# A change to a kernel

A Trainium2 kernel in Tile. Each change is traced through the code before it is run; then its result is given, and at the end why.

## The inputs

From the reference program:

~~~python
D_MODEL = 2048
BATCH = 1
SEQ = 256
DEPTH = 1
DEC_BATCH = 8
DEC_SEQ = 1
PAST_LEN = 2048
PAGE_SIZE = 128
MIX_WIDTH = D_MODEL
HEAD_DIM = 64
ATTN_WIDTH = MIX_WIDTH // 2
N_HEADS = ATTN_WIDTH // HEAD_DIM
N_KV_HEADS = max(1, N_HEADS // 8)
GRP = N_HEADS // N_KV_HEADS
WINDOW = 128
SSM_WIDTH = MIX_WIDTH - ATTN_WIDTH
SSM_CH_GROUP = 16
SSM_GROUPS = SSM_WIDTH // SSM_CH_GROUP
SSM_STATE = 64
D_FF = -(-8 * D_MODEL // (3 * 256)) * 256
PLE_DIM = 256
Q_WIDTH = N_HEADS * HEAD_DIM
KV_WIDTH = N_KV_HEADS * HEAD_DIM
IN_WIDTH = Q_WIDTH + 2 * KV_WIDTH + SSM_WIDTH
NORM_EPS = 1e-6
NEG_INF = -1e30
kernel_name = 'hymba_swa_sink_s5_decoder_step'
~~~

The reference program's inputs, by name, type and shape:

~~~text
x_prompt: float32 [1, 256, 2048]
x_sample: float32 [8, 1, 2048]
cache_k: float32 [1, 8, 128, 2, 64]
cache_v: float32 [1, 8, 128, 2, 64]
state_ssm_re: float32 [1, 8, 64, 64]
state_ssm_im: float32 [1, 8, 64, 64]
p_prompt: float32 [1, 1, 256, 256]
p_sample: float32 [1, 8, 1, 256]
g_pre_mix: float32 [1, 2048]
w_in: float32 [1, 2048, 2304]
attn_sinks: float32 [1, 16]
ssm_a_re: float32 [1, 64, 64]
ssm_a_im: float32 [1, 64, 64]
ssm_log_dt: float32 [1, 64]
ssm_b_re: float32 [1, 64, 64, 16]
ssm_b_im: float32 [1, 64, 64, 16]
ssm_c_re: float32 [1, 64, 16, 64]
ssm_c_im: float32 [1, 64, 16, 64]
ssm_d: float32 [1, 64, 16]
ssm_w_glu: float32 [1, 64, 16, 32]
g_attn_out: float32 [1, 1024]
g_ssm_out: float32 [1, 1024]
w_out: float32 [1, 2048, 2048]
g_post_mix: float32 [1, 2048]
g_pre_ffn: float32 [1, 2048]
w_gate_up: float32 [1, 2048, 11264]
w_down: float32 [1, 5632, 2048]
g_post_ffn: float32 [1, 2048]
w_ple_gate: float32 [1, 2048, 2048]
w_ple_proj: float32 [1, 256, 2048]
~~~

## The kernel

This version passes the check below. Parts that the changes do not touch are left out, as marked.

~~~python
import math
from contextlib import ExitStack
import numpy as np
import concourse.bass as bass
import concourse.tile as tile
from concourse import mybir
F32 = mybir.dt.float32
F32R = mybir.dt.float32r
I32 = mybir.dt.int32
ACTF = mybir.ActivationFunctionType
ALU = mybir.AluOpType
AX = mybir.AxisListType
P = 128
D = 2048
KD = D // P
T = 264
NP_ = 256
ND = 8
HD = 64
NH = 16
GRP = 8
DFF = 5632
KF = DFF // P
NGL = 32
EPS = 1e-6
LOOK = 2
NRAW = 4
NT2 = 1
NWARM = 14
NNAT = 6
PRIO = {"at": 2, "w": 3, "y": 3, "glu": 2, "x": 1, "g": 1, "set": 0, "xs": 3, "epi": 0, "nx": -1}
LEAD = [-1, 0.4, 8, 8]
ACC0, ACCU = 3, 10
RES = {"acc": ACC0, "bk": 8 - ACC0, "ws": 1, "yt": 1, "wt": 1, "X": 1, "sc": 1, "xt": 1, "ht": 1, "q": 2, "ut": 1, "ptt": 1, "sqa": 1, "gl": 1,
       "glu": 1, "sqo": 2, "io": 5, "gs": 2, "yo": 2, "sq": 2, "nrm": 1, "so": 2, "raw": NRAW, "wh": LOOK + 2, "wl": LOOK + 1}
def stream_plan():
    b = []
    def chunks(name, ms, nk):
        for m in ms:
            b.extend((name, m, k) for k in range(nk))
    def together(name, ms, nk):
        for k in range(nk):
            b.extend((name, m, k) for m in ms)
    together("in", [0, 4], 16)
    chunks("in", [1, 5, 2, 6, 3, 7, 8, 9] + list(range(10, 18)), 16)
    chunks("oa", range(16), 8)
    chunks("os", range(16), 8)
    chunks("pp", range(8), 2)
    together("gu", EARLY["gu"], 16)
    chunks("gu", [m for f in range(3, KF) for m in (f, KF + f) if m not in EARLY["gu"]], 16)
    chunks("dn", range(16), KF)
    chunks("pp", range(8, 16), 2)
    together("pg", EARLY["pg"], 16)
    chunks("pg", [m for m in range(16) if m not in EARLY["pg"]], 16)
    return [b[i:i + 8] for i in range(0, len(b), 8)]
EARLY = {"gu": (0, KF, 1, KF + 1, 2, KF + 2), "pg": (0, 1, 2, 3, 4, 5)}
UNITS = stream_plan()
NUNITS = len(UNITS)
NK = {"in": 16, "oa": 8, "os": 8, "pp": 2, "gu": 16, "dn": 44, "pg": 16}
class Pace:
    LAT = {"pe": 0.25, "dve": 0.22, "act": 0.24, "pool": 0.3, "sp": 0.0}
    def __init__(self):
        self.t = {"pe": 0.0, "dve": 0.0, "act": 0.0, "pool": 0.0, "sp": 0.0}
        self.link = 0.0
        self.table = None
        self.ev = {}
        self.tasks = []
        self.res = {n: [0.0] * c for n, c in RES.items()}
        self.cur = "pe"
    def use(self, eng, us):
        self.t[eng] += us
    def move(self, nbytes):
        self.t["sp"] += 0.5
        self.link = max(self.link, self.t["sp"] + 0.65) + nbytes / 350e3
    def sig(self, name, eng):
        self.ev[name] = self.link + 1.3 if eng == "sp" else self.t[eng] + self.LAT[eng]
    def rel(self, name, n=1):
        t = self.link + 1.3 if self.cur == "sp" else self.t[self.cur] + self.LAT[self.cur]
        self.res[name] = sorted(self.res[name] + [t] * n)
    def add(self, gen, ready=0.0, prio=5):
        task = {"g": gen, "ready": ready, "prio": prio, "n": len(self.tasks)}
        if self._advance(task):
            self.tasks.append(task)
    def _advance(self, task):
        try:
            r = next(task["g"])
        except StopIteration:
            return False
        eng, evs = r if isinstance(r, tuple) else (r, ())
        evs = [evs] if isinstance(evs, str) else list(evs)
        task["eng"], task["evs"] = eng, [e for e in evs if e[0] != "+"]
        task["res"] = [(n, int(c or 1)) for n, _, c in (e[1:].partition(":") for e in evs if e[0] == "+")]
        return True
    def run(self):
        while self.tasks:
            best = {}
            for task in self.tasks:
                if any(e not in self.ev for e in task["evs"]) or any(len(self.res[n]) < c for n, c in task["res"]):
                    continue
                eng = task["eng"]
                start = max([self.t[eng], task["ready"]] + [self.ev[e] for e in task["evs"]]
                            + [self.res[n][c - 1] for n, c in task["res"]])
                prio = task["prio"]
                key = (start, prio() if callable(prio) else prio)
                if eng not in best or key < best[eng][0]:
                    best[eng] = (key, task)
            if not best:
                raise RuntimeError("nothing can go on: " + str([(t["g"].__name__, t["eng"], t["evs"], t["res"]) for t in self.tasks]) + str(self.res))
            (start, _), task = min(best.values(), key=lambda b: b[0])
            eng = task["eng"]
            self.t[eng] = start
            for n, c in task["res"]:
                del self.res[n][:c]
            self.cur = eng
            more = self._advance(task)
            if more and task["eng"] == eng:
                task["ready"] = self.t[eng] + (0.13 if eng == "dve" else 0.0)
            else:
                task["ready"] = self.link + 1.3 if eng == "sp" else self.t[eng] + self.LAT[eng]
            if not more:
                self.tasks.remove(task)
def places(ap):
    i = np.array([ap.offset])
    for stride, n in ap.ap[1:]:
        i = (i[:, None] + stride * np.arange(n)[None]).reshape(-1)
    return i
def interleave(ops, issue=0.1, latency=0.13):
    writer, readers, deps = {}, {}, []
    for n, (_, args) in enumerate(ops):
        aps = [x for x in args if hasattr(x, "tensor")]
        d = set()
        for k, ap in enumerate(aps):
            t = ap.tensor.name
            w = writer.setdefault(t, np.full(2048, -1))
            i = places(ap)
            d.update(w[i].tolist())
            if k == 0:
                for m, j in readers.get(t, []):
                    if np.intersect1d(i, j).size:
                        d.add(m)
        for k, ap in enumerate(aps):
            if k:
                readers.setdefault(ap.tensor.name, []).append((n, places(ap)))
        writer[aps[0].tensor.name][places(aps[0])] = n
        deps.append(d - {-1, n})
    tail = [0.0] * len(ops)
    for n in reversed(range(len(ops))):
        for m in deps[n]:
            tail[m] = max(tail[m], tail[n] + issue + latency)
    order, end, t = [], {}, 0.0
    left = set(range(len(ops)))
    while left:
        ready = [(max([t] + [end[m] + latency for m in deps[n]]), -tail[n], n) for n in left if deps[n] <= end.keys()]
        t, _, n = min(ready)
        t += issue
        end[n] = t
        left.remove(n)
        order.append(ops[n][0])
    return order
def build(nc, tc, ctx, a):
    pace = Pace()
    V, S, G, PE, SP = nc.vector, nc.scalar, nc.gpsimd, nc.tensor, nc.sync
    def size(ap):
        n = 1
        for x in ap.shape[1:]:
            n *= x
        return n
    later = []
    def deferred(f):
        def g(*args):
            if later:
                later[-1].append((lambda: f(*args), args))
            else:
                f(*args)
        return g
    @deferred
    def tt(out, in0, in1, op):
        pace.use("dve", 0.065 + 1.042e-3 * size(out))
        V.tensor_tensor(out=out, in0=in0, in1=in1, op=op)
    def mul(out, in0, in1):
        tt(out, in0, in1, ALU.mult)
    def add(out, in0, in1):
        tt(out, in0, in1, ALU.add)
    def sub(out, in0, in1):
        tt(out, in0, in1, ALU.subtract)
    @deferred
    def stt(out, in0, scalar, in1, op0, op1):
        pace.use("dve", 0.07 + 1.042e-3 * size(out))
        V.scalar_tensor_tensor(out=out, in0=in0, scalar=scalar, in1=in1, op0=op0, op1=op1)
    @deferred
    def ts(out, in0, s1, op0, s2=None, op1=None):
        pace.use("dve", 0.07 + 1.042e-3 * size(out))
        if op1 is None:
            V.tensor_scalar(out=out, in0=in0, scalar1=s1, scalar2=None, op0=op0)
        else:
            V.tensor_scalar(out=out, in0=in0, scalar1=s1, scalar2=s2, op0=op0, op1=op1)
    @deferred
    def copy(out, in_):
        pace.use("dve", 0.065 + 0.52e-3 * size(out))
        V.tensor_copy(out=out, in_=in_)
    @deferred
    def recip(out, in_):
        pace.use("dve", 0.1)
        V.reciprocal(out=out, in_=in_)
    @deferred
    def fill(out, v):
        pace.use("dve", 0.1)
        V.memset(out, v)
    def pcopy(out, in_, scale=None):
        pace.use("pool", 0.1 + 1.0e-3 * size(out))
        if scale is None:
            G.tensor_copy(out=out, in_=in_)
        else:
            G.tensor_scalar(out=out, in0=in_, scalar1=scale, scalar2=None, op0=ALU.mult)
    def padd(out, in0, in1, op=ALU.add):
        pace.use("pool", 0.1 + 2.1e-3 * size(out))
        G.tensor_tensor(out=out, in0=in0, in1=in1, op=op)
    def act(out, in_, func=ACTF.Copy, **kw):
        own = {ACTF.Exp: 1, ACTF.Tanh: 1, ACTF.Gelu_apprx_tanh: 2, ACTF.Sigmoid: 3, ACTF.Silu: 4,
               ACTF.Abs_reciprocal_sqrt: 5}.get(func)
        if own and own != pace.table and not (func == ACTF.Tanh and pace.table in (1, 2, 3, 4)):
            pace.table = own
            pace.use("act", 1.28)
        pace.use("act", 0.07 + 0.833e-3 * size(out))
        S.activation(out=out, in_=in_, func=func, **kw)
    def mm(out, lhsT, rhs, cost, start=True, stop=True):
        pace.use("pe", cost)
        PE.matmul(out, lhsT, rhs, start=start, stop=stop)
    def tr(out, in_, ident):
        pace.use("pe", 0.11)
        PE.transpose(out, in_, ident)
    def dma(out, in_):
        n = 4.0
        for x in out.shape:
            n *= x
        pace.move(n)
        SP.dma_start(out=out, in_=in_)
    def r32(ap):
        return ap.bitcast(F32)
    const = ctx.enter_context(tc.tile_pool(name="const", bufs=1))
    big = ctx.enter_context(tc.tile_pool(name="big", bufs=1))
    raw_p = ctx.enter_context(tc.tile_pool(name="raw", bufs=NRAW))
    wh_p = ctx.enter_context(tc.tile_pool(name="wh", bufs=LOOK + 2))
    wl_p = ctx.enter_context(tc.tile_pool(name="wl", bufs=LOOK + 1))
    dram = ctx.enter_context(tc.tile_pool(name="dram", bufs=1, space=bass.MemoryType.DRAM))
    banks = ctx.enter_context(tc.tile_pool(name="banks", bufs=8, space=bass.MemoryType.PSUM))
    sm = ctx.enter_context(tc.tile_pool(name="sm", bufs=1))
    p1 = ExitStack()
    ph1 = p1.enter_context(tc.tile_pool(name="ph1", bufs=1))
    MID = {}
    def mid(shape, dt, tag, name, bufs=1):
        return MID["p"].tile(shape, dt, tag=tag, bufs=bufs, name=name)
    def bank(shape, name):
        return banks.tile(shape, F32, tag="bank", name=name)
    gains = const.tile([P, 80], F32, name="gains")
    hgss = const.tile([P, 8], F32, name="hgss")
    ident = const.tile([P, P], F32, name="ident")
    onesd = const.tile([P, P], F32, name="onesd")
    onesh = const.tile([P, P], F32, name="onesh")
    epst = const.tile([P, 1], F32, name="epst")
    spare = const.tile([P, 1], F32, name="spare")
    gpm, gat, gss = gains[:, 0:16], gains[:, 16:24], gains[:, 24:32]
    gpo, gpf, gff = gains[:, 32:48], gains[:, 48:64], gains[:, 64:80]
    raws, highs, lows = {}, {}, {}
    at = {"unit": 0}
    def w_load():
        for i in range(NUNITS):
            yield "sp", "+raw"
            raws[i] = raw_p.tile([P, 1024], F32, tag="raw", name="raw")
            if i == 0:
                for k in range(2):
                    dma(raws[i][:, 512 * k:512 * k + 512], a["w"][i][:, 512 * k:512 * k + 512])
                    pace.sig(f"raw0{k}", "sp")
                    if k == 0:
                        dma(sprm, a["sp"])
                        pace.sig("c_sp", "sp")
            else:
                dma(raws[i], a["w"][i])
            pace.ev[f"iss{i}"] = pace.t["sp"]
            pace.sig(f"raw{i}", "sp")
    def w_high():
        for i in range(NNAT, NUNITS):
            at["hi"] = i
            yield "act", [f"raw{i}", "+wh"]
            highs[i] = wh_p.tile([P, 1024], F32R, tag="wh", name="wh")
            act(highs[i], raws[i])
            pace.sig(f"wh{i}", "act")
    def w_low():
        for i in range(NNAT, NUNITS):
            at["lo"] = i
            yield "dve", [f"wh{i}", "+wl"]
            lows[i] = wl_p.tile([P, 1024], F32R, tag="wl", name="wl")
            sub(lows[i], raws.pop(i), r32(highs[i]))
            pace.rel("raw")
            pace.sig(f"wl{i}", "dve")
    def warm(func):
        act(spare, epst, func)
    def rstd(ssqs, ones, out, name, evs=()):
        yield "pe", ["+bk", "+nrm"]
        ps = bank([P, T], "ps_" + name)
        if len(ssqs) > 1:
            mm(ps, ones, ssqs[0], 0.45, stop=False)
            yield "pe", list(evs)
        mm(ps, ones, ssqs[-1]() if callable(ssqs[-1]) else ssqs[-1], 0.45, start=len(ssqs) == 1)
        yield "act"
        y0 = sm.tile([P, T], F32, tag="n_y0", name="n_y0")
        act(y0, ps, ACTF.Abs_reciprocal_sqrt, bias=epst)
        yield "dve"
        t1 = sm.tile([P, T], F32, tag="n_t1", name="n_t1")
        stt(t1, y0, -0.5, y0, ALU.mult, ALU.mult)
        stt(t1, ps, EPS, t1, ALU.add, ALU.mult)
        pace.rel("bk")
        stt(out, t1, 1.5, y0, ALU.add, ALU.mult)
        pace.rel("nrm")
    ops = {}
    XF = {}
    AH = {}
    R = {"in": ph1.tile([P, T], F32, tag="Rin", name="Rin")}
    R.update({n: sm.tile([P, T], F32, tag="R" + n, name="R" + n) for n in ("a", "s")})
    def prep_x():
        xt = big.tile([P, KD, T], F32, tag="X3", name="xt")
        XF["t"] = xt
        xr = big.tile([P, KD, T], F32, tag="X1", name="xr")
        XF["r"] = xr
        cuts = [0, 2, 4, 7, 10, 13, 16]
        for c, (k0, k1) in enumerate(zip(cuts, cuts[1:])):
            yield "sp", [f"iss{c - 1}"] if 0 < c < NRAW else []
            dma(xr[:, k0:k1, :], a["x"][:, k0:k1, :])
            pace.sig(f"xl{k0}", "sp")
            if c == 0:
                dma(gains, a["gains"])
                pace.sig("c_g", "sp")
            for k in range(k0, k1):
                pace.ev[f"xl{k}"] = pace.ev[f"xl{k0}"]
    def gain_x():
        for k in range(KD):
            yield "act", [f"xl{k}", "c_g"]
            if k == 0:
                ts(hgss, gss, 0.5, ALU.mult)
            act(XF["t"][:, k, :], XF["r"][:, k, :], scale=gpm[:, k:k + 1])
            pace.sig(f"x{k}", "act")
    def norm_x():
        ssq = ph1.tile([P, T], F32, tag="so", bufs=2, name="ssq_x")
        for k in range(KD):
            yield "act", [f"xl{k}", f"x{min(k, 1)}", "+sq"]
            xk = XF["r"][:, k, :]
            if k == 0:
                act(ssq, xk, ACTF.Square)
                pace.rel("sq")
            else:
                sq = ph1.tile([P, T], F32, tag="sq", bufs=2, name="sqx")
                act(sq, xk, ACTF.Square)
                yield "dve"
                add(ssq, ssq, sq)
                pace.rel("sq")
            pace.sig(f"xq{k}", "dve")
        yield from rstd([ssq], onesd, R["in"], "x")
        pace.sig("Rin", "dve")
    def split_x():
        yield "act", ["x15", "xq15"]
        xt = XF["t"]
        xa = big.tile([P, KD, T], F32R, tag="X1", name="xh")
        xb = big.tile([P, KD, T], F32R, tag="X2", name="xl")
        ops["in"] = (lambda k: xa[:, k, :], lambda k: xb[:, k, :])
        for k in range(KD):
            yield "act"
            act(xa[:, k, :], xt[:, k, :])
            yield "dve"
            sub(xb[:, k, :], xt[:, k, :], r32(xa[:, k, :]))
            pace.sig(f"xs{k}", "dve")
    def attn_start():
        yield "dve", ["xs15", "nat"]
        ah = big.tile([P, 16, T], F32R, tag="X3", name="aops")
        AH["t"] = ah
        ops["oa"] = (lambda k: ah[:, k, :], lambda k: ah[:, 8 + k, :])
        pace.sig("ah", "dve")
    def prep_p():
        yield "sp"
        pt = mid([P, 2, T], F32, "pt", "pt")
        dma(pt, a["p"])
        yield "act"
        pp = mid([P, 4, T], F32R, "ppo", "ppo")
        act(pp[:, 0:2, :], pt)
        yield "dve"
        sub(pp[:, 2:4, :], pt, r32(pp[:, 0:2, :]))
        ops["pp"] = (lambda k: pp[:, k, :], lambda k: pp[:, 2 + k, :])
        pace.sig("op_pp", "dve")
    kz = ph1.tile([P, 2, 256], F32, name="kz")
    vnat = ph1.tile([P, 2, P], F32, name="vnat")
    vself = ph1.tile([ND, P], F32, name="vself")
    ktd = ph1.tile([P, ND, 129], F32, name="ktd")
    vcd = ph1.tile([P, ND, P], F32, name="vcd")
    q32 = ph1.tile([P, ND, 32], F32, name="q32")
    dist = ph1.tile([P, 256], F32, name="dist")
    dbias = ph1.tile([P, 129], F32, name="dbias")
    hsc = ph1.tile([P, 9], F32, name="hsc")
    sinks = ph1.tile([P, 8, 4], F32, name="sinks")
    sinkd = ph1.tile([P, 2], F32, name="sinkd")
    dmask = ph1.tile([P, 2, 8], F32, name="dmask")
    ssq_a = ph1.tile([P, T], F32, name="ssq_a")
    ssq_s = sm.tile([P, T], F32, name="ssq_s")
    slopes = [2.0 ** (-8.0 * (h + 1) / NH) for h in range(NH)]
    def epi_k(ps):
        yield "dve", "Rin"
        for h in range(2):
            r = slice(64 * h, 64 * h + 64)
            mul(kz[r, h, :], ps[r, 0:256], R["in"][r, 0:256])
        mul(ktd[:, :, 128], ps[:, 256:264], R["in"][:, 256:264])
        pace.rel("acc")
        pace.sig("k", "dve")
        yield "sp"
        for h in range(2):
            r = slice(64 * h, 64 * h + 64)
            dma(a["o_k"][r, :], kz[r, h, 128:256])
        dma(a["o_kd"], ktd[:, :, 1:129])
        pace.sig("k_out", "sp")
    def epi_v(ps):
        yield "dve", "+q"
        vt = ph1.tile([P, T], F32, tag="q", bufs=2, name="vt")
        mul(vt, ps, R["in"])
        pace.rel("acc")
        yield "pe", "+bk"
        pv = bank([P, 3, P], "ps_v")
        for b in range(2):
            tr(pv[:, b, :], vt[:, 128 * b:128 * b + 128], ident)
        tr(pv[0:ND, 2, :], vt[:, 256:264], ident)
        pace.rel("q")
        yield "act"
        act(vnat, pv[:, 0:2, :])
        act(vself, pv[0:ND, 2, :])
        pace.rel("bk")
        pace.sig("v", "act")
        yield "sp"
        dma(a["o_v"], vnat[:, 1, :])
        ovd = a["o_vd"].rearrange("n r d -> r n d")
        dma(ovd[0:112], vcd[1:113, :, :])
        dma(ovd[112:127], vcd[113:128, :, :])
        dma(a["o_vd"][:, 127, :], vself)
        pace.sig("v_out", "sp")
    qt = {}
    def epi_q(ps, g):
        yield "dve", "+q"
        q = ph1.tile([P, T], F32, tag="q", bufs=2, name="q")
        qt[g] = q
        stt(q, ps, hsc[:, g:g + 1], R["in"], ALU.mult, ALU.mult)
        pace.rel("acc")
        yield "pool"
        for h in range(2):
            r = slice(64 * h, 64 * h + 64)
            pace.use("pool", 0.1)
            G.tensor_copy(out=q32[r, :, 8 * h + g], in_=q[r, 256:264])
        pace.sig(f"qd{g}", "pool")
        pace.sig(f"q{g}", "pool")
    def attn(g):
        yield "pe", [f"q{g}", "k", "v", "c_at"] + ([f"sfree{g - 1}"] if g else []) + ["+bk:2"]
        q = qt.pop(g)
        s0 = bank([P, 2, 128], "s0")
        s1 = bank([P, 2, 256], "s1")
        mm(s0, q[:, 0:128], kz[:, :, 0:128], 0.44)
        mm(s1, q[:, 128:256], kz[:, :, :], 0.86)
        pace.rel("q")
        yield "dve"
        s = ph1.tile([P, 768], F32, tag="s", bufs=1, name="s")
        mx = ph1.tile([P, 4], F32, tag="mx", bufs=2, name="mx")
        nm = ph1.tile([P, 4], F32, tag="nm", bufs=2, name="nm")
        es = ph1.tile([P, 4], F32, tag="es", bufs=2, name="es")
        den = ph1.tile([P, 4], F32, tag="den", bufs=2, name="den")
        for i, (dst, src, dd) in enumerate((
                (s[:, 0:128], s0[:, 0, :], dist[:, 128:256]), (s[:, 128:256], s0[:, 1, :], dist[:, 128:256]),
                (s[:, 256:512], s1[:, 0, :], dist), (s[:, 512:768], s1[:, 1, :], dist))):
            pace.use("dve", 0.13 + 1.042e-3 * size(dst))
            V.tensor_tensor_reduce(out=dst, in0=src, in1=dd, scale=-slopes[(i % 2) * GRP + g],
                                   scalar=sinks[:, g, i:i + 1], op0=ALU.add, op1=ALU.max, accum_out=mx[:, i:i + 1])
        pace.rel("bk", 2)
        ts(nm, mx, -1.0, ALU.mult)
        sub(es, sinks[:, g, :], mx)
        yield "act"
        act(es, es, ACTF.Exp)
        offs = [(0, 128), (128, 256), (256, 512), (512, 768)]
        for i, (b, e) in enumerate(offs):
            act(s[:, b:e], s[:, b:e], ACTF.Exp, bias=nm[:, i:i + 1], accum_out=den[:, i:i + 1])
        yield "dve"
        add(den, den, es)
        pace.use("dve", 0.1)
        V.reciprocal(out=den, in_=den)
        yield "act"
        for i, (b, e) in enumerate(offs):
            act(s[:, b:e], s[:, b:e], scale=den[:, i:i + 1])
        yield "pe", "+bk:2"
        pts = []
        for h in range(2):
            pt = bank([P, 3, P], "pt")
            tr(pt[:, 0, :], s[:, 128 * h:128 * h + 128], ident)
            for b in range(2):
                o = 256 + 256 * h + 128 * b
                tr(pt[:, 1 + b, :], s[:, o:o + 128], ident)
            pts.append(pt)
        pace.sig(f"sfree{g}", "pe")
        yield "act", "+ptt"
        ptt = ph1.tile([P, 2, 3, P], F32, tag="ptt", bufs=1, name="ptt")
        for h in range(2):
            act(ptt[:, h], pts[h])
        pace.rel("bk", 2)
        yield "pe", "+bk"
        o = bank([P, 256], "o")
        for h in range(2):
            r = slice(64 * h, 64 * h + 64)
            mm(o[r, :], vnat[:, 0, r], ptt[:, h, 0:2, :], 0.24, stop=False)
        for h in range(2):
            r = slice(64 * h, 64 * h + 64)
            mm(o[r, 128:256], vnat[:, 1, r], ptt[:, h, 2, :], 0.14, start=False)
        pace.rel("ptt")
        yield "act", ["+sqa", "ah"]
        ah = AH["t"]
        sq = ph1.tile([P, 256], F32, tag="sqa", bufs=1, name="sqa")
        act(ah[:, g, 0:256], o, scale=gat[:, g:g + 1])
        act(sq, o, ACTF.Square)
        yield "dve"
        stt(ah[:, 8 + g, 0:256], o, gat[:, g:g + 1], r32(ah[:, g, 0:256]), ALU.mult, ALU.subtract)
        pace.rel("bk")
        pace.rel("sqa")
        if g == 0:
            pace.use("dve", 0.2)
            V.tensor_copy(out=ssq_a[:, 0:256], in_=sq)
        else:
            add(ssq_a[:, 0:256], ssq_a[:, 0:256], sq)
        pace.sig(f"at{g}", "dve")
    def attn_dec():
        yield "pe", [f"qd{g}" for g in range(8)] + ["k", "v", "c_at", "+bk:2"]
        sd = [bank([P, 129], f"sd{i}") for i in range(2)]
        for n in range(ND):
            c = 32 * (n % 4)
            PE.matmul(sd[n // 4][c:c + 32, :], q32[:, n, :], ktd[:, n, :], start=True, stop=True, tile_position=(0, c))
            pace.use("pe", 0.13)
        yield "dve"
        s = ph1.tile([P, 2, 129], F32, name="sdec")
        for i in range(2):
            stt(s[:, i, :], sd[i], hsc[:, 8:9], dbias, ALU.mult, ALU.add)
        pace.rel("bk", 2)
        m4 = ph1.tile([P, 2], F32, name="md")
        nm = ph1.tile([P, 2], F32, name="nmd")
        es = ph1.tile([P, 2], F32, name="esd")
        den = ph1.tile([P, 2], F32, name="dend")
        pace.use("dve", 0.35)
        V.tensor_reduce(out=m4, in_=s, axis=AX.X, op=ALU.max)
        tt(m4, m4, sinkd, ALU.max)
        ts(nm, m4, -1.0, ALU.mult)
        sub(es, sinkd, m4)
        yield "act"
        act(es, es, ACTF.Exp)
        for i in range(2):
            act(s[:, i, :], s[:, i, :], ACTF.Exp, bias=nm[:, i:i + 1], accum_out=den[:, i:i + 1])
        yield "dve"
        add(den, den, es)
        pace.use("dve", 0.1)
        V.reciprocal(out=den, in_=den)
        pself = ph1.tile([P, 2, 8], F32, name="pself")
        for i in range(2):
            ts(s[:, i, :], s[:, i, :], den[:, i:i + 1], ALU.mult)
            ts(pself[:, i, :], dmask[:, i, :], s[:, i, 128:129], ALU.mult)
        yield "pe", "+bk"
        pt = bank([P, 4, P], "ptd")
        for i in range(2):
            tr(pt[:, i, :], s[:, i, 0:128], ident)
            tr(pt[0:ND, 2 + i, :], pself[:, i, :], ident)
        yield "act"
        ptd = ph1.tile([P, 2, P], F32, tag="ptd", name="ptd")
        psd = ph1.tile([ND, 2, P], F32, name="psd")
        act(ptd, pt[:, 0:2, :])
        act(psd, pt[0:ND, 2:4, :])
        pace.rel("bk")
        yield "pe", "+bk:2"
        od = [bank([P, P], f"od{i}") for i in range(2)]
        for i in range(2):
            mm(od[i], psd[:, i, :], vself, 0.9, stop=False)
        for n in range(ND):
            c = 32 * (n % 4)
            PE.matmul(od[n // 4][c:c + 32, :], ptd[:, n // 4, c:c + 32], vcd[:, n, :], start=False, stop=True, tile_position=(0, c))
            pace.use("pe", 0.13)
        yield "act"
        ods = ph1.tile([P, 2, P], F32, tag="ptd", name="ods")
        for i in range(2):
            act(ods[:, i, :], od[i])
        pace.rel("bk", 2)
        yield "pe", "+bk"
        ot = bank([P, 2, P], "otd")
        for i in range(2):
            tr(ot[:, i, :], ods[:, i, :], ident)
        yield "act"
        dec = ph1.tile([P, 8, 8], F32, name="decT")
        for h in range(2):
            r = slice(64 * h, 64 * h + 64)
            for i in range(2):
                act(dec[r, :, 4 * i:4 * i + 4],
                    ot[r, i, :].rearrange("p (n c) -> p c n", n=4)[:, 8 * h:8 * h + 8, :])
        pace.rel("bk")
        yield "dve"
        sqd = ph1.tile([P, 8, 8], F32, name="sqd")
        mul(sqd, dec, dec)
        pace.use("dve", 0.15)
        V.tensor_reduce(out=ssq_a[:, 256:264], in_=sqd.rearrange("p g n -> p n g"), axis=AX.X, op=ALU.add)
        mul(dec, dec, gat.unsqueeze(2).to_broadcast([P, 8, 8]))
        yield "act"
        ah = AH["t"]
        act(ah[:, 0:8, 256:264], dec)
        yield "dve"
        sub(ah[:, 8:16, 256:264], dec, r32(ah[:, 0:8, 256:264]))
        pace.sig("atd", "dve")
    def attn_norm():
        yield "pe", ["atd"] + [f"at{g}" for g in range(8)]
        pace.sig("op_oa", "pe")
        yield from rstd([ssq_a], onesh, R["a"], "a")
        pace.sig("Ra", "dve")
    sprm = ph1.tile([P, 3, NGL], F32, name="sprm")
    fw_re = ph1.tile([P, 8, NGL], F32, name="fw_re")
    al_re = ph1.tile([P, 8, NGL], F32, name="al_re")
    fw2 = ph1.tile([P, 2, 8, NGL], F32, name="fw2")
    al2 = ph1.tile([P, 2, 8, NGL], F32, name="al2")
    fw_im, al_im = fw2[:, 1], al2[:, 1]
    ct = ph1.tile([P, NGL, 32], F32, name="ct")
    st2 = ph1.tile([P, 2, NGL, 32], F32, name="st2")
    st = st2[:, 0]
    rho8 = ph1.tile([P, NGL], F32, name="rho8")
    as0 = ph1.tile([P, 2, NGL, ND], F32, name="as0")
    s0t = ph1.tile([P, 2, NGL, ND], F32, name="s0t")
    fst = ph1.tile([P, 2, NGL], F32, name="fst")
    T2 = [ph1.tile([P, 8, P], F32, name=f"T{i}") for i in range(NT2)]
    U2 = [ph1.tile([P, 8, 64], F32, name=f"U{i}") for i in range(2)]
    SB2 = [ph1.tile([P, 2, 4, P], F32, name=f"SB{i}") for i in range(1)]
    us = [dram.tile([8, 16, 8, 64], F32, name=f"us{e}") for e in range(8)]
    ut = ph1.tile([P, 8, 64], F32, name="ut")
    ys = [dram.tile([8, 16, 8, 2, 64], F32, name=f"ys{q}") for q in range(4)]
    td = [dram.tile([240, P], F32, name=f"td{i}") for i in range(2)]
    ppd = dram.tile([16, P, T], F32, name="ppd")
    x1d = dram.tile([P, KD, T], F32, name="x1d")
    smalls = {}
    rt1, rt2, rsh, rho = [ph1.tile([P, 2, 4, 32], F32, name=n) for n in ("rt1", "rt2", "rsh", "rho")]
    def small(name, dt=F32):
        if name not in smalls:
            smalls[name] = ph1.tile([P, NGL], dt, name="z_" + name)
        return smalls[name]
    def exp_poly(out, x):
# ... lines 643 to 656 left out
    def cmul(ore, oim, are, aim, bre, bim, t):
        mul(t[0], are, bre)
        mul(t[1], aim, bim)
        mul(t[2], are, bim)
        mul(t[3], aim, bre)
        sub(ore, t[0], t[1])
        add(oim, t[2], t[3])
    def ssm_setup():
# ... lines 665 to 724 left out
        def scr():
            return [SC.rearrange("p a b c -> p (a b c)")[:, n:n + 8 * NGL].rearrange("p (a g) -> p a g", a=8)
                    for n in (0, 8 * NGL)] + [x.rearrange("p a g k -> p (a g k)").rearrange("p (a g) -> p a g", a=8)
                                              for x in (rt1, rt2)]
        def bc(x, n):
            return x.unsqueeze(1).to_broadcast([P, n, NGL])
# ... lines 731 to 746 left out
        stt(fw_im, fw_re, -1.0, fw_im, ALU.mult, ALU.subtract)
        parts = [("tab", ["c_sp"], list(steps))]
        steps.clear()
        RT = [x.rearrange("p a g k -> p (a g k)").rearrange("p (a g) -> p a g", a=8) for x in (rt1, rt2, rsh, rho)]
        def scr():
            return RT
# ... lines 753 to 772 left out
        while n < 32:
# ... lines 774 to 783 left out
            if n < 32:
# ... lines 785 to 790 left out
                pc, psn = npc, nps
        parts.append(("rot", [], list(steps)))
        steps.clear()
        w = [x.rearrange("p a g -> p (a g)").rearrange("p (g n) -> p g n", n=ND) for x in scr()]
# ... lines 795 to 807 left out
    def minus():
        yield "act"
        act(st2[:, 1], st, scale=-1.0)
        pace.sig("rot2", "act")
    def gsl(e):
        return slice(4 * e, 4 * e + 4)
    XT, HG = {}, {}
    def view_j(tab, e):
        return tab[:, :, gsl(e)].rearrange("p j g -> p g j").unsqueeze(3).to_broadcast([P, 4, 8, 16])
    SC = ph1.tile([P, 4, 8, 16], F32, name="sc")
    def outer(o, tre, tab, b, bs, e):
        mul(SC, view_j(tre, e), bs.unsqueeze(2).to_broadcast([P, 4, 8, 16]))
        for ri in range(2):
            yield "dve"
            mul(o[:, ri], view_j(tab[:, ri], e), b[:, 1 - ri].unsqueeze(2).to_broadcast([P, 4, 8, 16]))
        yield "dve"
        o, t = o.rearrange("p r g j c -> p r (g j c)"), SC.rearrange("p g j c -> p (g j c)")
        add(o, o, t.unsqueeze(1).to_broadcast([P, 2, 512]))
        pace.rel("sc")
    def ssm_x(e):
        yield "sp", ["+X", "+xt", "iss1"]
        xtab = ph1.tile([P, 512], F32, tag="xtab", name="xtab")
# ... lines 830 to 833 left out
        bs = ph1.tile([P, 4, 16], F32, tag="bs", name="bs")
# ... lines 835 to 838 left out
        X = ph1.tile([P, 2, 4, 8, 16], F32, tag="X", name="X")
# ... lines 840 to 853 left out
        xt = ph1.tile([P, 4, 2, 2, 64], F32, tag="XT", bufs=1, name="XT")
        XT[e] = xt
        ht = ph1.tile([P, P], F32, tag="ht", name="ht")
# ... lines 857 to 866 left out
        t7 = ph1.tile([P, P], F32, tag="t7", name="t7")
# ... lines 868 to 876 left out
    def ssm_g(e):
        yield "sp", [f"G{e - 1}"] if e else ["iss1"]
        c = ph1.tile([P, 2, 4, 16], F32, tag="cm", name="cm")
        dma(c, a["cm"][e])
        cs = ph1.tile([P, 4, 16], F32, tag="cs", name="cs")
        yield "pool"
        padd(cs, c[:, 0], c[:, 1], ALU.subtract)
        yield "dve", ["tab", "+sc"] + ([f"Y{e - 1}"] if e > 0 else [])
        g_ = ph1.tile([P, 2, 4, 8, 16], F32, tag="G", name="G")
        HG[e] = g_
        yield from outer(g_, fw_re, fw2, c, cs, e)
        pace.sig(f"G{e}", "dve")
    def ssm_w(e):
# ... lines 890 to 904 left out
        ws = ph1.tile([P, 4, P], F32, tag="ws", bufs=1, name="ws")
# ... lines 906 to 913 left out
        wt = ph1.tile([P, 2, 4, 41], F32, tag="wt", name="wt")
# ... lines 915 to 930 left out
        SB = SB2[0]
# ... lines 932 to 946 left out
    def ssm_side(e):
# ... lines 948 to 954 left out
        SB = SB2[0]
# ... lines 956 to 959 left out
    def ssm_y(e):
# ... lines 961 to 965 left out
        py = bank([P, 4, P], "py")
# ... lines 967 to 976 left out
        gy = ph1.tile([P, 4, P], F32, tag="ws", bufs=1, name="gy")
# ... lines 978 to 985 left out
        yt = ph1.tile([P, 4, P], F32, tag="yt", name="yt")
# ... lines 987 to 992 left out
    def ssm_glu(c, first):
        yield "sp", [f"ys{c % 4}0", f"ys{c % 4}1", "+gl", "+glu"]
        gt = ph1.tile([P, T], F32, tag="gt", bufs=1, name="gt")
        wg = ph1.tile([P, 2, P], F32, tag="wg", bufs=1, name="wg")
# ... lines 997 to 1007 left out
        sg = ph1.tile([P, T], F32, tag="sg", name="sg")
        act(sg, zb, ACTF.Tanh, scale=0.5)
        yield "dve"
        s = ph1.tile([P, T], F32, tag="so", bufs=2, name="so")
# ... lines 1012 to 1018 left out
        sq = ph1.tile([P, T], F32, tag="sq", bufs=2, name="sqs")
# ... lines 1020 to 1030 left out
    def ssm_norm():
        yield "pe", [f"sop{c}" for c in range(8)]
        pace.sig("op_os", "pe")
        yield from rstd([ssq_s], onesh, R["s"], "s")
        pace.sig("Rs", "dve")
    def ssm_out():
        yield "sp", [f"fst{e}" for e in range(8)]
        dma(a["o_st"], fst)
        yield "sp", [f"sd{e}" for e in range(8)]
        dma(a["o_sd"], as0)
        pace.sig("ssm_out", "sp")
    def epi_u(ps, c):
        yield "dve", ["+ut", "Rin", "c_zero"]
        pm = "p (k j) -> p j k"
        mul(ut[:, :, 0:32], ps[:, 0:256].rearrange(pm, j=8), R["in"][:, 0:256].rearrange(pm, j=8))
        mul(ut[:, 7, 33:41], ps[:, 256:264], R["in"][:, 256:264])
        mul(ut[:, 0, 41:49], ps[:, 256:264], R["in"][:, 256:264])
        pace.rel("acc")
        yield "sp"
        dma(us[c].rearrange("j c g k -> (c g) j k"), ut)
        pace.rel("ut")
        pace.sig(f"us{c}", "sp")
    X2 = {}
    def epi_oa(ps, m):
        yield "dve", "Ra"
        mul(X2["o"][:, m, :], ps, R["a"])
        pace.rel("acc")
        pace.sig(f"oa{m}", "dve")
# ... lines 1059 to 1104 left out
        def square(k):
            yield "act"
            act(sq[:, k, :], o[:, k, :], ACTF.Square)
            pace.sig(f"sf{k}", "act")
# ... lines 1109 to 1128 left out
    def epi_pp(ps, m):
        yield "act", "+io"
        t = mid([P, T], F32, "io", "ppt", 5)
        act(t, ps)
        pace.rel("acc")
        yield "sp"
        dma(ppd[m], t)
        pace.rel("io")
        pace.sig(f"pp{m}", "sp")
    gps = {}
    def fpart(f):
        if f < 8:
            t = X2["f0"]
            return t[:, f, :], t[:, 8 + f, :]
        t = X2["f1"]
        return t[:, 0, f - 8, :], t[:, 1, f - 8, :]
# ... lines 1145 to 1190 left out
    def ffn_end():
        yield "sp", ["x1d"]
        x1 = big.tile([P, KD, T], F32, tag="X3", name="x1")
# ... lines 1194 to 1197 left out
        X2["x2h"] = big.tile([P, KD, T], F32R, tag="X2", name="x2h")
# ... lines 1199 to 1203 left out
        def part(k):
            yield "dve"
            stt(o2[:, k, :], o2[:, k, :], gff[:, k:k + 1], R["o"], ALU.mult, ALU.mult)
            yield "dve"
            add(o2[:, k, :], o2[:, k, :], x1[:, k, :])
            yield "act"
            act(xh[:, k, :], o2[:, k, :])
            if k == 0:
                pace.sig("pg_first", "act")
            yield "dve"
            sub(xl[:, k, :], o2[:, k, :], r32(xh[:, k, :]))
            pace.sig(f"x2_{k}", "dve")
# ... lines 1216 to 1218 left out
    def fetch_pp(m):
        yield "sp", [f"pp{m}", "+io"]
        pps[m] = mid([P, T], F32, "io", "ppr", 5)
        dma(pps[m], ppd[m])
        pace.sig(f"ppr{m}", "sp")
# ... lines 1224 to 1241 left out
    EPI = {
# ... lines 1243 to 1260 left out
    with ExitStack() as order:
# ... lines 1262 to 1296 left out
        def enter(name):
            if name == "oa":
                X2["o"] = big.tile([P, KD, T], F32, tag="X2", name="oo")
                ops["sop"] = big.tile([P, 16, T], F32R, tag="X1", name="sops")
# ... lines 1301 to 1303 left out
            if name == "os":
                order.enter_context(tc.manual_schedule())
                p1.close()
                MID["p"] = ctx.enter_context(tc.tile_pool(name="mid", bufs=1))
                X2["xs"] = mid([P, 2, KD, T], F32, "f1", "xs")
                pace.add(prep_p(), prio=3)
                X2["hl"] = big.tile([P, KD, T], F32R, tag="X3", name="hl")
# ... lines 1311 to 1317 left out
            if name == "dn":
                X2["o2"] = big.tile([P, KD, T], F32, tag="X1", name="o2")
# ... lines 1320 to 1323 left out
        def mix_start():
            yield "dve", ["os14"]
            X2["hh"] = big.tile([P, KD, T], F32R, tag="X1", name="hh")
            pace.add(mix_end(), prio=0)
        def x_again():
            yield "sp"
            for k in (0, 8):
                dma(X2["xs"][:, 0, k:k + 8, :], a["x"][:, k:k + 8, :])
            pace.sig("x_again", "sp")
        def ffn_start():
            yield "dve", ["x1d"]
            X2["f0"] = big.tile([P, 16, T], F32R, tag="X2", name="f0")
            pace.sig("f_at", "dve")
            yield "dve", ["Rf"]
            X2["f1"] = mid([P, 2, KF - 8, T], F32R, "f1", "f1")
            pace.sig("f1_at", "dve")
        def need_op(name, k):
            if name == "in":
                return f"xs{k}"
            if name in ("oa", "os", "pp"):
                return "op_" + name
            if name == "gu":
                return f"h{k}"
            if name == "dn":
                return f"f{k}"
            return f"x2_{k}"
# ... lines 1350 to 1440 left out
    def cols(v):
        return np.ascontiguousarray(np.asarray(v).reshape(-1, P).T)
# ... lines 1443 to 1467 left out
    def st(v):
        v = np.asarray(v)
        return v.reshape((2, NGL, 64) + v.shape[2:])
# ... lines 1471 to 1475 left out
    def eighths(v):
        return v.reshape(P, 2, 8, 4, -1).transpose(2, 0, 1, 3, 4).reshape(8, P, -1)
# ... lines 1478 to 1507 left out
_OUTS = {
# ... lines 1509 to 1511 left out
def kernel(**inputs):
# ... lines 1513 to 1517 left out
    for n, v in arrays.items():
        a[n] = nc.dram_tensor("in_" + n, v.shape, F32, kind="ExternalInput").ap()
    for n, shape in _OUTS.items():
        a[n] = nc.dram_tensor(n, shape, F32, kind="ExternalOutput").ap()
# ... lines 1522 to 1535 left out
~~~

## The check

Each version is built for the chip and then run in the instruction-level simulator with its race detector on. The run must end, and the outputs must be finite and agree with the reference within bounds. A version can fail by a data race, a semaphore race, a deadlock, NaN or inf, wrong values, a read of memory that it has not written, or a refusal by the build. The simulator fills memory that was never written with NaN and refuses most reads of bytes that still belong to an earlier tile. Tile gives a tile its slot at its first write; tiles of one tag take their slots in the order in which the code first writes them, while other ready work may be reordered; a deadlock over slots is found when the kernel is built.

## Change 1, to the kernel above

~~~diff
--- before.py
+++ after.py
@@ -41,8 +41,8 @@
     def together(name, ms, nk):
         for k in range(nk):
             b.extend((name, m, k) for m in ms)
-    together("in", [0, 4], 16)
-    chunks("in", [1, 5, 2, 6, 3, 7, 8, 9] + list(range(10, 18)), 16)
+    together("in", [8, 9], 16)
+    chunks("in", [10, 11, 12, 13, 14, 15, 16, 17, 0, 4, 1, 5, 2, 6, 3, 7], 16)
     chunks("oa", range(16), 8)
     chunks("os", range(16), 8)
     chunks("pp", range(8), 2)
~~~

### Trace

1. The diff has one hunk, in `stream_plan`. The `together` pair of "in" goes from chunks [0, 4] to [8, 9]. The `chunks` order becomes 10..17, then 0, 4, 1, 5, 2, 6, 3, 7. It touches `UNITS`, the order of the epilogues `epi_q`, `epi_k`, `epi_v`, `epi_u`, the tags "q", "s", "ptt", "bank", the `Pace` resources "acc", "q", "ut", "bk", and the tags X1, X2, X3 of `big`.

2. Left out are `stream`, `EPI`, `_layout`, `enter` in part and the `ssm_*` bodies. The verdict rests on the printed lines.

3. Is any chunk lost or doubled? {8, 9}, {10..17} and {0..7} give 18 chunks of 16 blocks, which is 288 blocks or 36 units, as before. `NUNITS` and every unit from 36 on are unchanged, and no unit straddles "in" and "oa".

4. Which chunk is what? From the widths, `Q_WIDTH` 1024 is chunks 0..7, K is 8, V is 9 and the 1024 SSM columns are 10..17. The `EPI` table that fixes this mapping is among the omitted lines.

5. Units by hand, new order. Units 0..3 hold (8,k),(9,k) for k = 0..15. Units 4-5 hold chunk 10, units 6-7 chunk 11, units 18-19 chunk 17, units 20-21 chunk 0 and units 34-35 chunk 7. With `NNAT = 6`, `w_high` and `w_low` start at unit 6. The unsplit units now cover chunks 8, 9, 10 instead of 0, 4, 1. The boundary still falls between whole chunks: two interleaved ones, then one.

6. Do K and V wait forever for `Rin` while they hold accumulators? `ACC0` is 3. `epi_k` yields `"dve", "Rin"` and holds one "acc". `epi_v` holds a second, and chunk 10 takes the third, with `epi_u` waiting on `["+ut", "Rin", "c_zero"]`. `Rin` comes from `norm_x`, which needs `xl{k}`, `x{min(k, 1)}`, "+sq", and through `rstd` "+bk" and "+nrm". "bk" has 8 − 3 = 5 units and none of these is an accumulator. `Rin` therefore arrives and all three are released.

7. Is `R["in"]` read before it is written? `epi_v` and `epi_q` do not list "Rin". Both need `ps`, whose last block needs all of x. `epi_v` runs `mul(vt, ps, R["in"])` once chunk 9 finishes, at the end of unit 3. That is the same stream position at which chunks 0 and 4 finished before. `epi_q` has the same bare form, `yield "dve", "+q"` followed by `stt(q, ps, hsc[:, g:g + 1], R["in"], ...)`. No printed line orders `epi_v` or the first two runs of `epi_q` after `pace.sig("Rin", "dve")`. The gate would have to lie in the code that launches the epilogues, which is left out. The printed code therefore neither closes nor proves this read.

8. Tag "q", `bufs=2`, with `RES["q"] = 2`. In the new order `vt` is written first. It takes a slot and gives it back at `pace.rel("q")` after its three transposes, which need only "+bk". Chunk 0's epilogue then takes a slot, and `attn` frees it after `mm(s0, ...)` and `mm(s1, ...)`.

9. Can the attention chain block the "q" slots? `attn(g)` waits on `sfree{g - 1}`, so it runs g = 0, 1, …, 7. If chunks 0, 4 meant g = 0 and 4, the sequence 0, 4, 1 would leave g = 4 holding a slot until `sfree3`. Chunk 5 would then take the other slot and g = 2 would starve. The relative order 0, 4, 1, 5, 2, 6, 3, 7 is identical before and after the change, so the chunk-to-g mapping is untouched.

10. The old order needs a second look. There the eight listed chunks come before 8 and 9, while `attn` needs "k" and "v" to free a q slot. With 2 slots and 3 accumulators, eight q chunks ahead of K could never drain in the passing version. So the mapping in step 4 cannot be the `EPI` mapping. Something among the first old chunks must be K and V, or the order within "in" is a permuted layout. The fit with the printed constants is that chunks 0 and 4 are K and V or SSM chunks, and that `epi_u` with c = 0..7 arrives as 0, 4, 1, 5, matching `ys{c % 4}0`, `ys{c % 4}1`. That reading puts u in 0..7, K and V in 8, 9 and q in 10..17. Step 4, and steps 6 to 9 where they use it, are corrected to this.

11. Under the corrected mapping the first pair is K and V, and q chunks g = 0..7 follow in `sfree` order. In the old order `epi_u` came first and listed "Rin". Now `epi_k` and `epi_v` come first, and `epi_v` lists only "+q". It can be traced at the end of unit 3, close to when `norm_x` finishes 16 squares, the adds and `rstd`, whose priority "nx" is −1. `R["in"]` is traced as a single tile, so a read traced before the `stt(out, ...)` of `rstd` would hit unwritten bytes. Chunk 10's `epi_q` has the same gap one chunk later.

12. Can attention stall the stream? `attn(0)` holds a "bk" at `yield "act", ["+sqa", "ah"]`. "ah" needs `xs15` and "nat" (end of unit 5), neither of which needs further q slots, so it drains.

13. Weighing: no slot cycle appears in the printed lines. The leading fault is `mul(vt, ps, R["in"])` ungated by "Rin". It depends on modelled timing: four fp32 units on PE against `norm_x` at top priority on ACT. A read of unwritten `R["in"]` is the forecast, with a pass as the close second.

Verdict before the run: it reads memory that it has not written, or goes out of bounds (chance of passing: 45 in 100).

### Result

The version read memory that it had not written, or went out of bounds.

~~~text
RuntimeError: Attempt to read data for sbuf tensor Rin_88 (id: 13) accessed memory that's uninitialized
~~~

## Trying a fix

Steps 7 and 11 found it: `Rin_88` is `R["in"]`, which `epi_v` and `epi_q` multiply by without listing "Rin". Both need that gate. Likely, the moved-up epilogues also outrun the constants and caches behind "c_at", so their readers need that event too.

~~~diff
--- before.py
+++ after.py
@@ -409,5 +409,5 @@
         pace.rel("acc")
         pace.sig("k", "dve")
-        yield "sp"
+        yield "sp", ["c_at"]
         for h in range(2):
             r = slice(64 * h, 64 * h + 64)
@@ -416,9 +416,9 @@
         pace.sig("k_out", "sp")
     def epi_v(ps):
-        yield "dve", "+q"
+        yield "dve", ["Rin", "+q"]
         vt = ph1.tile([P, T], F32, tag="q", bufs=2, name="vt")
         mul(vt, ps, R["in"])
         pace.rel("acc")
-        yield "pe", "+bk"
+        yield "pe", ["c_at", "+bk"]
         pv = bank([P, 3, P], "ps_v")
         for b in range(2):
@@ -431,5 +431,5 @@
         pace.rel("bk")
         pace.sig("v", "act")
-        yield "sp"
+        yield "sp", ["c_at"]
         dma(a["o_v"], vnat[:, 1, :])
         ovd = a["o_vd"].rearrange("n r d -> r n d")
@@ -440,5 +440,5 @@
     qt = {}
     def epi_q(ps, g):
-        yield "dve", "+q"
+        yield "dve", ["Rin", "c_at", "+q"]
         q = ph1.tile([P, T], F32, tag="q", bufs=2, name="q")
         qt[g] = q
~~~

Every printed reader of `R["in"]` is now traced after `rstd` writes it, and `norm_x` needs no accumulator, so that wait ends. The "c_at" waits could stall the build if the event depends on later units. The SSM chunks now come last, so `p1.close()` on entering "os" may precede the end of the `ssm_*` work. That hidden risk leaves a pass somewhat better than even. Chance of passing: 56 in 100.

The patched version passed the check.

The run confirms the "Rin" gates as a cure, though the patched version was not run on a chip. The four "c_at" waits rest on a guess about left-out loads. No run tested them alone or showed a need for them, so they may add more order than the fault needs. They give up some freedom to start `epi_q`, the transposes of `epi_v` and the output transfers early. "The SSM chunks now come last" is likely only, since `EPI` is left out. The feared stall and early `p1.close()` did not show.

## Why change 1 failed

The deciding rule comes from the code: `Pace.run` issues in modelled-time order, a task waits only for what its `yield` lists, and Tile draws dependencies from that traced order, so a read traced before the write does not wait for it. Before the change, chunks 0, 4, 1, likely `epi_u`, held all three accumulators until "Rin", which likely protected the later ones. A chip would be harmed too, scaling the projection by stale SBUF bytes (not run on a chip).

The trace in hindsight. The forecast before the first run was right. Step 11 decided it. Step 4's "`Q_WIDTH` 1024 is chunks 0..7" and "the 1024 SSM columns are 10..17" are likely false: 2 "q" slots plus 3 accumulators admit five q chunks, not eight, ahead of K. Step 6's chunk 10 "with `epi_u` waiting" inherits that; the epilogue is likely `epi_q`. So does step 8's "Chunk 0's epilogue then takes a slot": the slot likely goes to chunk 10's. Step 10 withdrew all of these, by inference, since `EPI` is left out. The unit counts of steps 3 and 5 recount correctly. The result settles step 7's doubt (no left-out gate on "Rin" covers the read that faulted, though the message does not say whether that is in `epi_v` or `epi_q`) and step 13's timing doubt. Step 11's priority "nx" for `norm_x`, step 12's "nat" at unit 5 and step 13's "fp32 units" were guesses about left-out lines.

To carry over. When a change reorders the work of a kernel whose issue order comes from listed events, check that every consumer moved earlier lists the event of each tile it reads, or is still ordered after that event by something else it waits for. An earlier consumer holding a shared resource may have supplied that wait implicitly.
